# A change to a kernel

A Trainium2 kernel in raw Bass. Each change is traced through the code before it is run; then its result is given, and at the end why.

## The inputs

From the reference program:

~~~python
D_MODEL = 1024
BATCH = 1
SEQ = 512
DEPTH = 2
GRID_W = 64
Q_BLOCK = 128
ROPE_THETA = 10000.0
EPS = 1e-6
GQA_HEADS = 8
GQA_KV_HEADS = 2
GQA_GROUP = GQA_HEADS // GQA_KV_HEADS
GQA_HEAD_DIM = 64
GQA_WIDTH = GQA_HEADS * GQA_HEAD_DIM
GQA_KV_WIDTH = GQA_KV_HEADS * GQA_HEAD_DIM
MLA_HEADS = 8
MLA_Q_RANK = 256
MLA_KV_RANK = 128
MLA_NOPE_DIM = 64
MLA_ROPE_DIM = 32
MLA_V_DIM = 64
MLA_QK_DIM = MLA_NOPE_DIM + MLA_ROPE_DIM
MLA_WIDTH = MLA_HEADS * MLA_V_DIM
MIX_WIDTH = GQA_WIDTH + MLA_WIDTH
IN_SIZES = (GQA_WIDTH, GQA_KV_WIDTH, GQA_KV_WIDTH, MLA_Q_RANK, MLA_KV_RANK + MLA_ROPE_DIM)
IN_WIDTH = sum(IN_SIZES)
IN_OFFSETS = tuple(int(v) for v in np.cumsum(IN_SIZES)[:-1])
MEM_TOKENS = 256
MEM_HEADS = 4
MEM_HEAD_DIM = 128
MEM_WIDTH = MEM_HEADS * MEM_HEAD_DIM
N_EXPERTS = 16
EXPERT_FF = 512
EC_CAPACITY_FACTOR = 2
CTX_LEN = 256
N_GROUPS = 4
GROUP_W = D_MODEL // N_GROUPS
HEAD_DIM = 64
N_HEADS = GROUP_W // HEAD_DIM
NA_WIN_ROWS = 8
NA_WIN_COLS = 16
def setup_inputs(seed=0):
    out = dict(first_inputs(seed))
    for name, value in second_inputs(seed + 1).items():
        if name != "x":
            out[name + "_2"] = value
    return out
def setup_inputs(seed=0):
    import zlib
    import numpy as np
    out = dict(_drawn_inputs(seed))
    spreads = {}
    factors = {'gqa_q_norm': 3.982,
     'gqa_k_norm': 3.686,
     'mla_q_norm': 3.524,
     'out_norm_gqa': 2.927,
     'out_norm_mla': 3.155,
     'ln_mem': 8.0,
     'ln_mem_kv': 8.0,
     'ln_ffn': 3.695,
     'ln_final': 2.809,
     'norm1_g_2': 7.996,
     'norm2_g_2': 4.569,
     'na_rpb_2': 41.251,
     'sgu_ln_g_2': 8.0,
     'sgu_ln_b_2': 8.0,
     'sgu_b_2': 8.0,
     'diff_lq1_2': 8.0,
     'diff_lk1_2': 8.0,
     'diff_lq2_2': 8.0,
     'diff_lk2_2': 8.0,
     'diff_subln_g_2': 64.0,
     'final_g_2': 9.061}
    for name, (base, spread) in spreads.items():
        noise = np.random.default_rng([zlib.crc32(name.encode()), seed]).standard_normal(out[name].shape)
        drawn = base * np.exp(spread * noise) if base else spread * noise
        out[name] = __import__('jax').numpy.asarray(drawn.astype(out[name].dtype))
    for name, factor in factors.items():
        out[name] = (out[name] * factor).astype(out[name].dtype)
    return out
~~~

## The kernel

This version passes the check below. Parts that the changes do not touch are left out, as marked.

~~~python
import math
from contextlib import ExitStack
import numpy as np
import concourse.bass as bass
from concourse import mybir
from concourse.alu_op_type import AluOpType as ALU
F32 = mybir.dt.float32
F32R = mybir.dt.float32r
ACT = mybir.ActivationFunctionType
AX = mybir.AxisListType.X
ADD, MUL, SUB, MAX = ALU.add, ALU.mult, ALU.subtract, ALU.max
P = 128
D = 1024
KD = D // P
T = 512
TB = T // P
CT = 256
L = 2
# ... lines 19 to 22 left out
EXPERTS, CAP, FF = 16, 64, 512
# ... lines 24 to 31 left out
TURN, VALUES = 3, 5
# ... lines 33 to 114 left out
    slots = np.tile(np.arange(CAP, dtype=f), (P, 1))
# ... lines 116 to 143 left out
BLOCKS = {}
# ... lines 145 to 151 left out
    lead, (rows, cols) = a.shape[:-2], a.shape[-2:]
    parts = []
# ... lines 154 to 159 left out
ENGINES = ("tensor_step", "vector_step", "scalar_step", "pool_step")
class Steps:
    def __init__(self, known, sems):
        self.known, self.sems, self.at = known, sems, {}
    def put(self, key, value):
        assert key not in self.at, key
        self.at[key] = value
    def after(self, key):
        sem, value = self.known[key] if self.known is not None else ("tensor_step", 1)
        return self.sems[sem], value
class Done:
    def __init__(self, steps, name):
        self.steps, self.name, self.count = steps, name, 0
    def __call__(self, *keys):
        self.count += 1
        for key in keys:
            self.steps.put(key, (self.name, self.count))
        return self.steps.sems[self.name], 1
    def meet(self, name):
# ... lines 179 to 182 left out
        return [(self.steps.sems[o], value) for o, value in others if value > 0]
class Ring:
    def __init__(self, steps, name, slots):
        self.steps, self.name, self.slots, self.n, self.owner, self.former = steps, name, slots, 0, {}, None
    def take(self, key):
        slot = self.n % len(self.slots)
        self.n += 1
        self.former = self.free(self.owner[slot]) if slot in self.owner else None
# ... lines 191 to 199 stand in the diff
    ctx = ExitStack()
    with ctx:
        def sem(name):
            return ctx.enter_context(nc.semaphore(name))
        tensor_step, vector_step, scalar_step, pool_step = (sem(n) for n in ENGINES)
        sems = dict(zip(ENGINES, (tensor_step, vector_step, scalar_step, pool_step)))
        st = Steps(known, sems)
        after = st.after
# ... lines 208 to 215 left out
        def sb(name, n, dtype=F32, stack=ctx):
            return stack.enter_context(nc.sbuf_tensor(name, [P, n], dtype))
# ... lines 218 to 220 left out
        X = sb("x", KD * T)[:, :].rearrange("p (k t) -> p k t", k=KD)
# ... lines 222 to 225 left out
        def rounded(name, at, n):
            with ExitStack() as place:
                if at:
                    sb(f"below_{name}", at, stack=place)
# ... lines 230 to 236 stand in the diff
        def v1(name, l=None, k=0, rows=P):
            c = V1[name if l is None else (name, l)] + k
            return vec1[0:rows, c:c + 1]
        class Carve:
# ... lines 241 to 253 left out
            def rounded(self, name, *dims):
                at = self.at
                self(*dims)
# ... lines 257 to 264 stand in the diff
            chunks.append((key, src, dims))
        def packed(key, name, lead, i, *dims):
            at, n = BLOCKS[name][i]
# ... lines 268 to 351 left out
        for n, key in enumerate(load_order):
# ... lines 353 to 362 left out
            if is_ff(key):
                splits += 1
                if splits > 2:
                    for z in range(2):
# ... lines 367 to 377 stand in the diff
        def turned(S, u):
            return S["PT"][u[4]] if isinstance(S["PT"], list) else S["PT"]
# ... lines 380 to 411 left out
        LAM = [c(8) for _ in range(L)]
# ... lines 413 to 415 left out
        for l in range(L):
            c = Carve(base2)
            H = c(KD, T + CT)
# ... lines 419 to 428 left out
            b = dict(H=H, YG=Y2, **{n: c.rounded(f"na_{n}{l}", 2, T + CT) for n in ("QH", "QL", "KH", "KL")}, V=c(6, 256),
                     MASK=com["AC"].slots[0], ZERO=com["AC"].slots[1][:, 0:1], BM=Ring(st, "BM" + t, com["SQ"].slots), **com)
            b.update(paired(c, t, T + CT, 4, (2, 2), [com["N"]]))
# ... lines 432 to 440 stand in the diff
            c = Carve(base2 + 2 * KD * (T + CT))
            b.update(H=c(KD, T + CT), **common(c, f".ff{l}", 2, 2))
# ... lines 443 to 448 left out
        def units(kind, l, pairs, blocks, heads=2):
            return [(kind, l, j, q, h) for j in pairs for q in range(blocks) for h in range(heads)]
# ... lines 451 to 453 left out
            return [pu + (h,) for h in range(1 if pu[0] == "x" else 2)]
        NG = 4 * TB
# ... lines 456 to 463 stand in the diff
            sems[name] = sem(name)
            st.put(key, (name, 16))
            return sems[name]
        small = {key: small_sem(key) for key in [("mats",), ("vec1",), ("vec2",), ("ctx",)]
# ... lines 468 to 479 left out
        def _(eng):
# ... lines 481 to 506 left out
            def tile(key, lhs, rhs, n=T, rows=P, free=(), ring=PB, needs=()):
                o = ring.take(key)[0:rows, 0:n]
                if ring.former:
                    eng.wait_ge(*after(ring.former))
                for k, (a, b) in enumerate(zip(lhs, rhs)):
                    if needs:
                        eng.wait_ge(*after(needs[k]))
                    i = mm(o, a, b, k == 0, k == len(lhs) - 1)
                i.then_inc(*done(("out", key), *free))
            def norm_sum(tag, S, k, nk, ones, n=T, ring=PO):
# ... lines 517 to 533 left out
                i.then_inc(*done(S["SQ"].free((tag, k)), *((("out", ("ms", tag)),) if k == nk - 1 else ())))
            def norm_sums(tag, S, ks, nk, ones, n=T, ring=PO):
                for k in ks:
# ... lines 537 to 551 stand in the diff
                    if PO.former:
# ... lines 553 to 559 stand in the diff
                for c in range(blocks):
                    for h, u in enumerate(us):
                        i = mm(o[rows * h:rows * h + rows, q * P:(q + 1) * P], V(u, c), turned(S, u).get(u)[:, c, :], c == 0, c == blocks - 1)
                i.then_inc(*done(*[turned(S, u).free(u) for u in us], *((("out", okey),) if last else ())))
# ... lines 564 to 568 left out
            def shares(okey, S, nq, heads):
                eng.wait_ge(*after(("rs", okey)))
                o = take_bank(("rb", okey))
                r = S["RS"].get(okey)
                rows = P // heads
                for q in range(nq):
                    for h in range(heads):
                        i = mm(o[rows * h:rows * h + rows, q * P:(q + 1) * P], r[:, q * heads + h:q * heads + h + 1].broadcast_to([P, rows]), mat("ident"))
                i.then_inc(*done(("out", ("rb", okey)), S["RS"].free(okey)))
            def attend_blocks(pus, S, score, V, blocks, okey, nq, between=None, turn_lag=1, value_lag=2):
                for i in range(len(pus) + value_lag):
# ... lines 580 to 586 left out
                    if value_lag <= i:
                        pu = pus[i - value_lag]
                        us = heads_of(pu)
                        last = pu[3] == nq(pu) - 1
# ... lines 591 to 609 stand in the diff
                if l == 0:
# ... lines 611 to 678 left out
                        tile(("S", u), [S["QM"].get((l, h))[0:QK, q * P:q * P + P]], [S["KM"].get((l, h))[0:QK, :]],
                             free=(S["QM"].free((l, h)), S["KM"].free((l, h))) if q == TB - 1 else ())
# ... lines 681 to 720 left out
                H = S["H"]
# ... lines 722 to 730 left out
                    tile(("S", pu + (0,)), [S["QT"][:, j, q * P:q * P + P]], [S["KT"][:, j, :]], n=CT)
# ... lines 732 to 744 left out
                H = S["H"]
# ... lines 746 to 890 left out
            for l in range(L):
                S = B["four", l]
                H = S["H"]
# ... lines 894 to 988 left out
                def beside(g):
                    return lambda i: out_proj(g, range(2 * i - 2, 2 * i)) if 1 <= i <= KD // 2 else None
# ... lines 991 to 1007 left out
                S = B["df", l]
# ... lines 1009 to 1041 stand in the diff
                S = B["ff", l]
                parts = (("", slice(0, T), T, "n2x"), ("c", slice(T, T + CT), CT, "n2c"))[:1 + both]
# ... lines 1044 to 1079 left out
        def _(eng):
# ... lines 1081 to 1087 left out
            def squares(tag, S, srcs, n=T, needs=None):
                for k, a in enumerate(srcs):
                    if needs:
                        eng.wait_ge(*after(needs(k)))
                    r, key = (S["AC"], tag) if k == 0 and summed_first(tag) else (S["SQ"], (tag, k))
                    s = r.take(key)
                    if r.former:
                        eng.wait_ge(*after(r.former))
                    act(s[:, 0:n], a, ACT.Square).then_inc(*done(("sq", tag, k)))
# ... lines 1097 to 1105 left out
            def copy(dst, key, src, *keys, ring=PB, **k):
                eng.wait_ge(*after(("out", key)))
                act(dst, src, **k).then_inc(*done(ring.free(key), *keys))
            def keys_down(u, S, blocks):
                ring = turned(S, u)
                pt = ring.take(u)
                if ring.former:
                    eng.wait_ge(*after(ring.former))
                for part in range(0, blocks, 4):
                    n = min(4, blocks - part)
                    key = ("T", u, part)
                    eng.wait_ge(*after(("out", key)))
                    act(pt[:, part:part + n, :], PB.get(key)[:, 0:n * P].rearrange("p (c q) -> p c q", c=n)).then_inc(*done(PB.free(key), ("pt", u, part)))
# ... lines 1119 to 1133 left out
            def shares(okey, S, nq):
                b = S["RB"].take(okey)
                if S["RB"].former:
                    eng.wait_ge(*after(S["RB"].former))
                copy(b[:, 0:nq * P], ("rb", okey), PB.get(("rb", okey))[:, 0:nq * P], ("rbc", okey))
            def attend_blocks(pus, S, one, blocks, okey, nq, between=None, turn_lag=1, value_lag=2):
                for i in range(len(pus) + value_lag):
                    if between:
                        between(i)
                    if turn_lag <= i < len(pus) + turn_lag and len(heads_of(pus[i - turn_lag])) == 2:
                        keys_down(heads_of(pus[i - turn_lag])[0], S, blocks(pus[i - turn_lag]))
                    if i < len(pus):
# ... lines 1146 to 1159 stand in the diff
                S = B["mix", l]
                H, tag = S["H"], ("mix", l)
# ... lines 1162 to 1164 left out
                def high(t):
                    eng.wait_ge(*after(("rope", l, t)))
                    act(S["H5R"][:, t, :], S["TA"].get(("g", l, t))).then_inc(*done(("high5", l, t)))
# ... lines 1168 to 1229 left out
                H = S["H"]
# ... lines 1231 to 1317 left out
            for l in range(L):
                both = l == 0
                S = B["four", l]
                H = S["H"]
# ... lines 1322 to 1396 left out
                def na_exps(pu):
# ... lines 1398 to 1402 left out
                    for u in heads_of(pu):
                        eng.wait_ge(*after(("nb", u)))
                        p, at = S["PR"].get(u), 2 * pu[3] + u[4]
                        src = p if pu[0] == "n" else PB.get(("Sc", u))[:, 0:CT]
                        act(p if pu[0] == "n" else p[:, 0:CT], src, ACT.Exp, bias=S["ST"].get(u)[:, 0:1], scale=-1.0,
                            accum_out=r[:, at:at + 1]).then_inc(*done(*((PB.free(("Sc", u)),) if pu[0] == "nc" else ()), S["ST"].free(u), ("e", u)))
                attend_blocks(na_blocks(l), S, na_exps, lambda pu: 6 if pu[0] == "n" else 2, okey, lambda pu: TB if pu[0] == "n" else 2)
                for other in meet(("df", l)):
                    eng.wait_ge(*other)
# ... lines 1412 to 1467 stand in the diff
                S = B["ff", l]
                def high(n):
                    kind, s, i = order[n]
# ... lines 1471 to 1475 left out
                    act(a, weights[slot_of[key]][:, :]).then_inc(*done(("high", key)))
# ... lines 1477 to 1515 left out
        def _(eng):
# ... lines 1517 to 1537 left out
            def apply(tag, S, src, dst, gains, names, n=T, ring=PO, frees=()):
                y = rstd(tag, S, ring, n)
                for k in range(len(src)):
                    keys = names(k) + ((S["Y"].free(tag),) if k == len(src) - 1 else ()) + (tuple(frees[k]) if frees else ())
                    stt(dst[k], src[k], gains(k), y, MUL, MUL).then_inc(*done(*keys))
# ... lines 1543 to 1548 left out
                    eng.tensor_reduce(s[:, 0:1], PB.get(("S", u))[:, 0:n], AX, MAX, negate=True).then_inc(*done(("nb", u)))
            def keys_down(u, S, blocks):
                ring = turned(S, u)
                pt = ring.take(u)
                if ring.former:
                    eng.wait_ge(*after(ring.former))
                for part in range(0, blocks, 4):
                    n = min(4, blocks - part)
                    key = ("T", u, part)
                    eng.wait_ge(*after(("out", key)))
                    eng.tensor_copy(pt[:, part:part + n, :], PB.get(key)[:, 0:n * P].rearrange("p (c q) -> p c q", c=n)).then_inc(*done(PB.free(key), ("pt", u, part)))
# ... lines 1560 to 1566 stand in the diff
                eng.wait_ge(*after(("rbc", okey)))
                tt(dst, PO.get(okey)[:, 0:w], S["RB"].get(okey)[:, 0:w], MUL).then_inc(*done(PO.free(okey), S["RB"].free(okey), key))
                eng.wait_ge(vector_step, done.count)
            def attend_blocks(pus, S, first, blocks, okey, nq, dst, between=None, turn_lag=1, value_lag=2):
                for i in range(len(pus) + value_lag + 1):
# ... lines 1572 to 1579 left out
                    if turn_lag <= i < len(pus) + turn_lag:
                        pu = pus[i - turn_lag]
# ... lines 1582 to 1612 stand in the diff
                for other in meet(tag):
# ... lines 1614 to 1648 left out
                R, E, K = slice(64, 96), slice(96, 128), S["KR"]
# ... lines 1650 to 1685 left out
                H = S["H"]
# ... lines 1687 to 1693 left out
                H = S["H"]
# ... lines 1695 to 1714 left out
                E = slice(0, EXPERTS)
# ... lines 1716 to 1831 left out
            for l in range(L):
# ... lines 1833 to 1923 left out
                def na_tops(pu):
                    for u in heads_of(pu):
# ... lines 1926 to 1933 left out
                            eng.tensor_reduce(s[:, 0:1], PB.get(("Sc", u))[:, 0:CT], AX, ALU.min).then_inc(*done(("nb", u)))
# ... lines 1935 to 1937 left out
                        eng.tensor_tensor_reduce(p[:, 0:T], PB.get(("S", u)), S["BM"].get(u), 1.0, 3.0e38, ADD, ALU.min,
                                                 s[:, 0:1]).then_inc(*done(PB.free(("S", u)), S["BM"].free(u)))
                        eng.wait_ge(vector_step, done.count)
                        eng.wait_ge(*after(("out", ("Sc", u))))
                        eng.tensor_tensor_reduce(p[:, T:T + CT], PB.get(("Sc", u))[:, 0:CT], S["ZERO"].broadcast_to([P, CT]), 1.0, s[:, 0:1], ADD, ALU.min,
                                                 s[:, 0:1]).then_inc(*done(PB.free(("Sc", u)), ("nb", u)))
                def beside(g):
                    return lambda i: add_out(g, range(2 * i - 2, 2 * i)) if 1 <= i <= KD // 2 else None
                attend_blocks(na_blocks(l), S, na_tops, lambda pu: 6 if pu[0] == "n" else 2, okey, lambda pu: TB if pu[0] == "n" else 2,
                              lambda pu: (S["YG"][:, pu[2], 0:T], ("y2", l, 1, pu[2], 0)) if pu[0] == "n" else (S["YG"][:, pu[2], T:T + CT], ("y2", l, 1, pu[2], 1)),
                              beside(2))
                for other in meet(("df", l)):
# ... lines 1950 to 2014 stand in the diff
                S = B["ff", l]
                def low(n):
                    kind, s, i = order[n]
# ... lines 2018 to 2021 left out
                    eng.wait_ge(*after(("high", key)))
# ... lines 2023 to 2053 left out
        def _(eng):
# ... lines 2055 to 2063 left out
                eng.tensor_tensor(a, S[ring].get(rkey)[0:rows, :], tab_c[0:rows, :], MUL).then_inc(*done(("ta", rkey)))
# ... lines 2065 to 2072 left out
                        eng.tensor_tensor(a, a, S["SQ"].get((tag, k))[:, 0:n], ADD).then_inc(*done(S["SQ"].free((tag, k)), *((("summed", tag),) if k == KD - 2 else ())))
# ... lines 2074 to 2085 left out
                    eng.tensor_tensor(q, q, S["TAB"][64:96, 2, :], MUL).then_inc(*done(("qc", l, h)))
# ... lines 2087 to 2103 left out
            for l in range(L):
# ... lines 2105 to 2128 left out
                for n in range(len(us)):
                    if n + 1 < len(us):
                        fetch(n + 1)
                    eng.wait_ge(*after(("bl", us[n])))
                    b = S["BM"].get(us[n])
                    eng.tensor_tensor(b, S["MASK"], b, SUB).then_inc(*done(("bm", us[n])))
                    eng.wait_ge(pool_step, done.count)
                for other in meet(("df", l)):
# ... lines 2137 to 2144 stand in the diff
                        cosine(("dqr", l, n, j), (l, n, j), S, S["TAB"][:, 0, :])
                add_squares(S, [(("n2x", l), T), (("n2c", l), CT)][:2 - l])
# ... lines 2147 to 2154 left out
    one = np.zeros((P, N1), f)
    two = np.zeros((P, N2), f)
    def put(dst, at, a):
        dst[:, at:at + a.shape[1]] = a
# ... lines 2159 to 2200 left out
    _, steps = program(None)
# ... lines 2202 to 2205 left out
~~~

## The check

Each version is built for the chip and then run in the instruction-level simulator with its race detector on. The run must end, and the outputs must be finite and agree with the reference within bounds. A version can fail by a data race, a semaphore race, a deadlock, NaN or inf, wrong values, a read of memory that it has not written, or a refusal by the build. The simulator fills memory that was never written with NaN and refuses most reads of bytes that still belong to an earlier tile. The race detector takes semaphore waits and drains, with what follows from them, as order. Queue order serves between TensorE's matmuls and transposes, except in the row-tile case below; on another engine it does not order a compute instruction's write after an earlier compute instruction's read, whatever the distance. It also counts as data races, when nothing orders them, two engines on one PSUM bank and 32-partition quadrant, reads included; two matmuls from different row tiles of one tiling mode into one bank and quadrant; and two Pool instructions in which different Q7 cores both read or both write the same 16 partitions, the cores being counted from each operand's start partition. A wait on an engine's compute instruction covers its earlier compute instructions. Most reads of SBUF or PSUM bytes last written under another tensor's name are refused, padding included.

## Change 1, to the kernel above

~~~diff
--- before.py
+++ after.py
@@ -191,9 +191,20 @@
         self.owner[slot] = key
         self.steps.put(("slot", self.name, key), slot)
         return self.slots[slot]
+    def take_pair(self, key):
+        self.n += self.n % 2
+        slot = self.n % len(self.slots)
+        self.n += 2
+        formers = [self.free(self.owner[i]) for i in (slot, slot + 1) if i in self.owner]
+        self.owner[slot] = self.owner[slot + 1] = key
+        self.steps.put(("slot", self.name, key), slot)
+        return self.pairs[slot // 2], formers
     def get(self, key):
         known = self.steps.known
         return self.slots[0 if known is None else known[("slot", self.name, key)]]
+    def get_pair(self, key):
+        known = self.steps.known
+        return self.pairs[0 if known is None else known[("slot", self.name, key)] // 2]
     def free(self, key):
         return ("free", self.name, key)
 def build(nc, A, known):
@@ -230,7 +241,8 @@
                 return sb(name, n, F32R, stack=place)
         HH, HL, *HIDS = [rounded(name, KEPT + i * KD * (T + CT), KD * (T + CT))[:, :].rearrange("p (k t) -> p k t", k=KD)
                          for i, name in enumerate(("tokens_high", "tokens_low", "hidden_0", "hidden_1"))]
-        banks = [ctx.enter_context(nc.psum_tensor(f"bank_{i}", [P, 512], F32)) for i in range(8)]
+        pairs = [ctx.enter_context(nc.psum_tensor(f"banks_{i}", [P, 1024], F32)) for i in range(4)]
+        banks = [pairs[i // 2][:, 512 * (i % 2):512 * (i % 2) + 512] for i in range(8)]
         def mat(name, k=P, m=P):
             i = MATS.index(name) * P
             return mats[0:k, i:i + m]
@@ -257,8 +269,9 @@
                 return self.shaped(rounded(name, at, self.at - at)[:, :], dims)
             def ring(self, name, n, *dims):
                 return Ring(st, name, [self(*dims) for _ in range(n)])
-        PB = Ring(st, "PB", [b[:, :] for b in banks[0:6]])
-        PO = Ring(st, "PO", [b[:, :] for b in banks[6:8]])
+        PB = Ring(st, "PB", banks[0:6])
+        PB.pairs = [p[:, :] for p in pairs[0:3]]
+        PO = Ring(st, "PO", banks[6:8])
         W = Ring(st, "W", [w[:, :] for w in weights])
         chunks = []
         def chunk(key, src, *dims):
@@ -367,11 +380,9 @@
                         holder[4 + 2 * ((splits - 1) % 2) + z] = SPLIT[key[1]].free(key)
         used = []
         def common(c, tag, sq=3, sums=1):
-            return dict(SQ=c.ring("SQ" + tag, sq, T), Y=c.ring("Y" + tag, 2, T), N=c(T), AC=c.ring("AC" + tag, sums, T))
+            parts = dict(SQ=c.ring("SQ" + tag, sq, T), Y=c.ring("Y" + tag, 2, T), N=c(T), SUMS=c(sums, T))
+            return dict(parts, AC=Ring(st, "AC" + tag, [parts["SUMS"][:, i, :] for i in range(sums)]))
         summed_first = lambda tag: tag[0] in ("mem", "moe", "fin1", "fin2", "n2x", "n2c") or tag in (("mix", 1), ("n1x", 1), ("n1c", 1))
-        def attention(c, tag, nk, p_slots, t_slots):
-            return dict(PR=c.ring("PR" + tag, p_slots, nk), PT=c.ring("PT" + tag, t_slots, nk // P, P),
-                        ST=c.ring("ST" + tag, 6, 16))
         def paired(c, tag, nk, p_slots, t_slots, spread=None):
             return dict(RB=Ring(st, "RB" + tag, spread) if spread else c.ring("RB" + tag, 1, T), RS=c.ring("RS" + tag, 3, 8), PR=c.ring("PR" + tag, p_slots, nk),
                         PT=[c.ring(f"PT{h}" + tag, n, nk // P, P) for h, n in enumerate(t_slots)], ST=c.ring("ST" + tag, 6, 1))
@@ -432,9 +443,10 @@
             B["na", l] = b
             c = Carve(base3)
             t = f".df{l}"
-            b = dict(H=H, YG=Y2, Q=c(T + CT), KZ=c(4, T + CT), V=c(6, 256), TAB=c(2, T),
-                     QR=c.ring("QR" + t, 1, T), TA=c.ring("TA" + t, 1, T), TBB=c(T), **com)
-            b.update(attention(c, t, T + CT, 4, 4))
+            b = dict(H=H, YG=Y2, **{n: c.rounded(f"df_{n}{l}", 2, T + CT) for n in ("QH", "QL", "KH", "KL")}, V=c(6, 256), TAB=com["SUMS"],
+                     QR=Ring(st, "QR" + t, com["SQ"].slots), TA=c.ring("TA" + t, 1, T), TBB=c(T), **com)
+            b.update(RB=c.ring("RB" + t, 1, T), RS=c.ring("RS" + t, 3, 8), PR=c.ring("PR" + t, 4, T + CT),
+                     PT=c.ring("PT" + t, 3, 6, P), ST=c.ring("ST" + t, 6, 8))
             B["df", l] = b
             c = Carve(base2 + 4 * KD * (T + CT))
             b = dict(HH=HH, HL=HL, HID=Ring(st, f"HID{l}", HIDS), RT=c.ring(f"RT{l}", 2, T + CT))
@@ -456,8 +468,13 @@
         PREP_AT = [NG - 4, NG - 2] + [NG + 4 * j + 2 * h for j in range(3) for h in range(2)]
         def na_blocks(l):
             return blocks_of("n", l, range(2), TB) + (blocks_of("nc", l, range(2), 2) if l == 0 else [])
-        def df_units(l, j):
-            return units("d", l, [j], TB) + (units("dc", l, [j], 2) if l == 0 else [])
+        def df_units(l):
+            return [u for j in range(2) for u in units("d", l, [j], TB) + (units("dc", l, [j], 2) if l == 0 else [])]
+        DF_LAG, DF_POST = 2, 6
+        def df_ends(u):
+            return u[4] == 1 and u[3] == (TB if u[0] == "d" else 2) - 1
+        def df_okey(u):
+            return ("o" + u[0], u[1], u[2])
         block = ctx.enter_context(nc.Block())
         def small_sem(key):
             name = "load_" + "_".join(str(x) for x in key)
@@ -537,15 +554,23 @@
                     norm_sum(tag, S, k, nk, ones, n, ring)
             def turn(u, S, blocks, ready="p"):
                 eng.wait_ge(*after((ready, u)))
-                pk = (u, 0) if u[0] in ("d", "dc") else u
-                p = S["PR"].get(pk)
+                p = S["PR"].get(u)
                 for part in range(0, blocks, 4):
                     o = PB.take(("T", u, part))
                     if PB.former:
                         eng.wait_ge(*after(PB.former))
                     for c in range(part, min(part + 4, blocks)):
                         i = tr(o[:, (c - part) * P:(c - part + 1) * P], p[:, c * P:(c + 1) * P])
-                    i.then_inc(*done(("out", ("T", u, part)), *((S["PR"].free(pk),) if part + 4 >= blocks else ())))
+                    i.then_inc(*done(("out", ("T", u, part)), *((S["PR"].free(u),) if part + 4 >= blocks else ())))
+            def turn_wide(u, S, blocks):
+                eng.wait_ge(*after(("p", u)))
+                p = S["PR"].get((u, 0))
+                o, formers = PB.take_pair(("T", u))
+                for former in formers:
+                    eng.wait_ge(*after(former))
+                for c in range(blocks):
+                    i = tr(o[:, c * P:(c + 1) * P], p[:, c * P:(c + 1) * P])
+                i.then_inc(*done(("out", ("T", u)), S["PR"].free((u, 0))))
             def values(us, S, V, blocks, okey, first, last, q):
                 if first:
                     PO.take(okey)
@@ -553,7 +578,7 @@
                         eng.wait_ge(*after(PO.former))
                 o = PO.get(okey)
                 for u in us:
-                    for part in range(0, blocks, 4):
+                    for part in range(0, blocks, 4) if u[0] not in ("d", "dc") else (0,):
                         eng.wait_ge(*after(("pt", u, part)))
                 n = len(us)
                 rows = P // n
@@ -591,19 +616,6 @@
                         values(us, S, V, blocks(us[0]), okey(pu), pu[3] == 0, last, pu[3])
                         if last:
                             shares(okey(pu), S, nq(pu), len(us))
-            def attend(us, S, score, V, blocks, okey, nq, between=None, turn_lag=TURN, value_lag=VALUES):
-                for i in range(len(us) + value_lag):
-                    if between:
-                        between(i)
-                    if i < len(us):
-                        score(us[i])
-                    if turn_lag <= i < len(us) + turn_lag:
-                        turn(us[i - turn_lag], S, blocks(us[i - turn_lag]))
-                    if value_lag <= i:
-                        u = us[i - value_lag]
-                        heads = 1 if u[0] == "x" else 2
-                        if u[4] == heads - 1:
-                            values(us[i - value_lag - heads + 1:i - value_lag + 1], S, V, blocks(u), okey(u), u[3] == 0, u[3] == nq(u) - 1, u[3])
             for l in range(L):
                 S = B["mix", l]
                 H, tag = S["H"], ("mix", l)
@@ -1009,33 +1021,61 @@
                 project_rows("dv", "w_dv", 6)
                 wdq = weight(("w_dq", l))
                 wdk = weight(("w_dk", l))
-                def df_score(u):
+                def df_score(u, half):
                     kind, _, j, q, h = u
-                    for half in range(2):
-                        z = S["KZ"][:, 2 * h + half, :]
+                    for n in ("dq", "dk"):
+                        for key in [(n + "l", l, j, i) for i in range(2) if kind == "d" or i]:
+                            if both or n == "dk" or key[3] == 0:
+                                eng.wait_ge(*after(key))
+                    o, formers = PB.take_pair(("S", u, half))
+                    for former in formers:
+                        eng.wait_ge(*after(former))
+                    z = 2 * h + half
+                    r = slice(32 * z, 32 * z + 32)
+                    at = q * P + (0 if kind == "d" else T)
+                    for n, (a, b) in enumerate((("QH", "KH"), ("QH", "KL"), ("QL", "KH"))):
+                        lhs = S[a][r, j, at:at + P]
                         if kind == "d":
-                            lhs = [S["Q"][:, q * P:q * P + P]]
-                            tile(("S", u, half), lhs, [z[:, 0:T]])
-                            tile(("Sc", u, half), lhs, [z[:, T:T + CT]], n=CT)
-                        else:
-                            tile(("Sc", u, half), [S["Q"][:, T + q * P:T + q * P + P]], [z[:, T:T + CT]], n=CT)
-                for j in range(2):
-                    project("dq", "w_dq", [j], both, True, wdq)
-                    project("dk", "w_dk", [j], True, True, wdk)
-                    for n in ("dq", "dk"):
-                        eng.wait_ge(*after(("dqr", l, n, j)))
-                        tile(("drot", l, n, j), [mat("rot_diff")], [S["QR"].get((l, n, j))])
-                    for key in [("dqc", l, j, i) for i in range(1 + both)]:
-                        eng.wait_ge(*after(key))
-                    for key in [("dkc", l, j, i) for i in range(2)]:
-                        eng.wait_ge(*after(key))
-                    attend(df_units(l, j), S, df_score,
-                           lambda u, c: S["V"][:, c + (TB if u[0] == "dc" else 0), 64 * (2 * u[2] + u[4]):64 * (2 * u[2] + u[4]) + 64],
-                           lambda u: 6 if u[0] == "d" else 2, lambda u: ("o" + u[0], l, u[2]), lambda u: TB if u[0] == "d" else 2,
-                           beside(1) if j == 0 else None, 2, 3)
+                            mm(o[:, 0:T], lhs, S[b][r, j, 0:T], n == 0, n == 2)
+                        c = T if kind == "d" else 0
+                        i = mm(o[:, c:c + CT], lhs, S[b][r, j, T:T + CT], n == 0, n == 2)
+                    i.then_inc(*done(("out", ("S", u, half))))
+                def df_turn(n, j):
+                    eng.wait_ge(*after(("dqr", l, n, j)))
+                    tile(("drot", l, n, j), [mat("rot_diff")], [S["QR"].get((l, n, j))])
+                def df_norm(j):
                     norm_sums(("od", l, j), S, range(1), 1, "head64", ring=PB)
                     if both:
                         norm_sums(("odc", l, j), S, range(1), 1, "head64", CT, PB)
+                project("dq", "w_dq", [0], both, True, wdq)
+                project("dk", "w_dk", [0], True, True, wdk)
+                df_turn("dq", 0)
+                project("dq", "w_dq", [1], both, True, wdq)
+                df_turn("dk", 0)
+                project("dk", "w_dk", [1], True, True, wdk)
+                df_turn("dq", 1)
+                us = df_units(l)
+                for i in range(len(us) + DF_LAG + 1):
+                    if i == 0:
+                        df_turn("dk", 1)
+                    beside(1)(i)
+                    if i == len(us) // 2 + DF_POST:
+                        df_norm(0)
+                    if i < len(us):
+                        df_score(us[i], 0)
+                    if DF_LAG <= i < len(us) + DF_LAG:
+                        u = us[i - DF_LAG]
+                        turn_wide(u, S, 6 if u[0] == "d" else 2)
+                    if i < len(us):
+                        df_score(us[i], 1)
+                    if DF_LAG < i and us[i - DF_LAG - 1][4] == 1:
+                        u = us[i - DF_LAG - 1]
+                        values([u[:4] + (h,) for h in range(2)], S,
+                               lambda u, c: S["V"][:, c + (TB if u[0] == "dc" else 0), 64 * (2 * u[2] + u[4]):64 * (2 * u[2] + u[4]) + 64],
+                               6 if u[0] == "d" else 2, df_okey(u), u[3] == 0, df_ends(u), u[3])
+                        if df_ends(u):
+                            shares(df_okey(u), S, u[3] + 1, 2)
+                df_norm(1)
                 out_proj(3)
                 norm_pairs(2, l, S, range(KD - 2, KD))
                 meet(("ff", l))
@@ -1146,14 +1186,6 @@
                         one(pus[i])
                     if value_lag <= i and pus[i - value_lag][3] == nq(pus[i - value_lag]) - 1:
                         shares(okey(pus[i - value_lag]), S, nq(pus[i - value_lag]))
-            def attend(us, S, one, blocks, between=None, turn_lag=TURN):
-                for i in range(len(us) + turn_lag):
-                    if between:
-                        between(i)
-                    if i >= turn_lag:
-                        keys_down(us[i - turn_lag], S, blocks(us[i - turn_lag]))
-                    if i < len(us):
-                        one(us[i])
             exp_set()
             squares(("mix", 0), B["mix", 0], [X[:, k, :] for k in range(KD)], needs=lambda k: ("xin", k // 2))
             for l in range(L):
@@ -1412,56 +1444,72 @@
                 S = B["df", l]
                 for c in range(6):
                     copy(S["V"][:, c, :], ("dv", l, c), PB.get(("dv", l, c))[:, 0:256], ("dvc", l, c))
-                eng.wait_ge(*after(("dz", l)))
-                def df_one(u):
-                    kind = u[0]
-                    eng.wait_ge(*after(("nb", u)))
-                    s = S["ST"].get(u)
-                    for half in range(2):
-                        p = S["PR"].take((u, half))
-                        if S["PR"].former:
-                            eng.wait_ge(*after(S["PR"].former))
-                        b = s[:, 4 + half:5 + half]
-                        if kind == "d":
-                            act(p[:, 0:T], PB.get(("S", u, half)), ACT.Exp, bias=b, scale=32 ** -0.5, accum_out=s[:, 6 + 2 * half:7 + 2 * half]).then_inc(*done(PB.free(("S", u, half))))
-                            act(p[:, T:T + CT], PB.get(("Sc", u, half))[:, 0:CT], ACT.Exp, bias=b, scale=32 ** -0.5, accum_out=s[:, 7 + 2 * half:8 + 2 * half]).then_inc(*done(PB.free(("Sc", u, half)), *((("e", u),) if half else ())))
-                        else:
-                            act(p[:, 0:CT], PB.get(("Sc", u, half))[:, 0:CT], ACT.Exp, bias=b, scale=32 ** -0.5, accum_out=s[:, 6 + half:7 + half]).then_inc(*done(PB.free(("Sc", u, half)), *((("e", u),) if half else ())))
-                for j in range(2):
-                    if both:
-                        if j:
-                            eng.wait_ge(*after(("out", ("odc", l, 0))))
-                        r = S["QR"].take((l, "dq", j))
-                        if S["QR"].former:
-                            eng.wait_ge(*after(S["QR"].former))
-                        copy(r, ("dq", l, j), PB.get(("dq", l, j)), ("dqr", l, "dq", j))
-                        copy(S["Q"][:, T:T + CT], ("dq", l, j, "c"), PB.get(("dq", l, j, "c"))[:, 0:CT], ("dqc", l, j, 1))
-                    else:
-                        r = S["QR"].take((l, "dq", j))
-                        if S["QR"].former:
-                            eng.wait_ge(*after(S["QR"].former))
-                        copy(r, ("dq", l, j), PB.get(("dq", l, j)), ("dqr", l, "dq", j))
-                    r = S["QR"].take((l, "dk", j))
+                def df_raw(n, j):
+                    r = S["QR"].take((l, n, j))
                     if S["QR"].former:
                         eng.wait_ge(*after(S["QR"].former))
-                    copy(r, ("dk", l, j), PB.get(("dk", l, j)), ("dqr", l, "dk", j))
-                    key = ("dk", l, j, "c")
-                    eng.wait_ge(*after(("out", key)))
-                    if j:
-                        eng.wait_ge(*after(("out", ("od", l, 0))))
-                        if both:
-                            eng.wait_ge(*after(("out", ("odc", l, 0))))
-                    for z in range(4):
-                        act(S["KZ"][32 * z:32 * z + 32, z, T:T + CT], PB.get(key)[32 * z:32 * z + 32, 0:CT]).then_inc(*done(*((PB.free(key), ("dkc", l, j, 1)) if z == 3 else ())))
-                        eng.wait_ge(scalar_step, done.count)
-                    attend(df_units(l, j), S, df_one, lambda u: 6 if u[0] == "d" else 2, None, 2)
-                    eng.wait_ge(*after(("out", ("od", l, j))))
-                    squares(("od", l, j), S, [PO.get(("od", l, j))])
+                    scale = 32 ** -0.5 if n == "dq" else 1.0
+                    copy(r, (n, l, j), PB.get((n, l, j)), ("dqr", l, n, j), scale=scale)
+                    if both or n == "dk":
+                        key = (n, l, j, "c")
+                        eng.wait_ge(*after(("out", key)))
+                        act(S["QH" if n == "dq" else "KH"][:, j, T:T + CT], PB.get(key)[:, 0:CT], scale=scale).then_inc(*done((n + "h", l, j, 1)))
+                def df_high(n, j):
+                    eng.wait_ge(*after(("drope", l, n, j)))
+                    act(S["QH" if n == "dq" else "KH"][:, j, 0:T], S["TA"].get((l, n, j))).then_inc(*done((n + "h", l, j, 0)))
+                def df_exp(u, half):
+                    n = T + CT if u[0] == "d" else CT
+                    if u[3] == u[4] == half == 0:
+                        S["RS"].take(df_okey(u))
+                        if S["RS"].former:
+                            eng.wait_ge(*after(S["RS"].former))
+                    eng.wait_ge(*after(("nb", u, half)))
+                    p = S["PR"].take((u, half))
+                    if S["PR"].former:
+                        eng.wait_ge(*after(S["PR"].former))
+                    s = S["ST"].get(u)
+                    at = 2 * u[3] + u[4]
+                    total = s[:, 2:3] if half else S["RS"].get(df_okey(u))[:, at:at + 1]
+                    act(p[:, 0:n], PB.get_pair(("S", u, half))[:, 0:n], ACT.Exp, bias=s[:, half:half + 1],
+                        accum_out=total).then_inc(*done(PB.free(("S", u, half)), ("e", u, half)))
+                def df_down(u):
+                    n = 6 if u[0] == "d" else 2
+                    pt = S["PT"].take(u)
+                    if S["PT"].former:
+                        eng.wait_ge(*after(S["PT"].former))
+                    eng.wait_ge(*after(("out", ("T", u))))
+                    act(pt[:, 0:n, :], PB.get_pair(("T", u))[:, 0:n * P].rearrange("p (c q) -> p c q", c=n)).then_inc(*done(PB.free(("T", u)), ("pt", u, 0)))
+                def df_squares(j):
+                    for i in range(1 + both):
+                        cols = (slice(0, T), slice(T, T + CT))[i]
+                        squares((("od", "odc")[i], l, j), S, [S["YG"][:, j, cols]], (T, CT)[i], lambda k: ("od2", l, j, i))
+                def df_roots(j):
                     root(("od", l, j), S, PB)
                     if both:
-                        eng.wait_ge(*after(("out", ("odc", l, j))))
-                        squares(("odc", l, j), S, [PO.get(("odc", l, j))[:, 0:CT]], CT)
                         root(("odc", l, j), S, PB, CT)
+                tiles4 = [(n, j) for j in range(2) for n in ("dq", "dk")]
+                for t in range(5):
+                    if t < 4:
+                        df_raw(*tiles4[t])
+                    if 1 <= t:
+                        df_high(*tiles4[t - 1])
+                us = df_units(l)
+                for i in range(len(us) + DF_LAG + 1):
+                    if i == len(us) // 2 + DF_POST - 1:
+                        df_squares(0)
+                    if i == len(us) // 2 + DF_POST:
+                        df_roots(0)
+                    if i < len(us):
+                        df_exp(us[i], 0)
+                    if DF_LAG <= i < len(us) + DF_LAG:
+                        df_down(us[i - DF_LAG])
+                    if i < len(us):
+                        df_exp(us[i], 1)
+                    if DF_LAG < i and df_ends(us[i - DF_LAG - 1]):
+                        u = us[i - DF_LAG - 1]
+                        shares(df_okey(u), S, u[3] + 1)
+                df_squares(1)
+                df_roots(1)
                 mod_squares(2, l, S, both)
                 for other in meet(("ff", l)):
                     eng.wait_ge(*other)
@@ -1560,7 +1608,7 @@
             def shares(okey, S, us):
                 for u in us:
                     eng.wait_ge(*after(("e", u)))
-                r = S["RS"].get(okey)[:, 0:len(us)]
+                r = S["RS"].get(okey)
                 eng.reciprocal(r, r).then_inc(*done(("rs", okey)))
             def out_scaled(okey, S, w, dst, key):
                 eng.wait_ge(*after(("out", okey)))
@@ -1582,31 +1630,9 @@
                         if pu[3] == nq(pu) - 1:
                             shares(okey(pu), S, [u for q in range(nq(pu)) for u in heads_of(pu[:3] + (q,))])
                         keys_down(heads_of(pu)[-1], S, blocks(pu))
-            def share(u, S, n):
-                s = S["ST"].get(u)
-                eng.wait_ge(*after(("e", u)))
-                eng.reciprocal(s[:, 3:4], s[:, 2:3]).then_inc(*done())
-                eng.wait_ge(vector_step, done.count)
-                p = S["PR"].get(u)[:, 0:n]
-                ts(p, p, s[:, 3:4], None, MUL).then_inc(*done(("p", u), S["ST"].free(u)))
-            def attend(us, S, first, second, between=None, lag=1):
-                for i in range(len(us) + lag):
-                    if between:
-                        between(i)
-                    if i < len(us):
-                        first(us[i])
-                    if i >= lag:
-                        second(us[i - lag])
             def add_x(stage, m, key):
                 eng.wait_ge(*after(("out", key)))
                 tt(X[:, m, :], X[:, m, :], PB.get(key), ADD).then_inc(*done(PB.free(key), ("x", stage, m)))
-            def rope(key, rkey, S, tab_s, dst, rows=P, keys=(), ring="QR"):
-                eng.wait_ge(*after(("out", key)))
-                tt(S["TBB"][0:rows, :], PB.get(key)[0:rows, :], tab_s[0:rows, :], MUL).then_inc(*done(PB.free(key)))
-                eng.wait_ge(vector_step, done.count)
-                eng.wait_ge(*after(("ta", rkey)))
-                tt(dst, S["TA"].get(rkey)[0:rows, :], S["TBB"][0:rows, :], ADD).then_inc(*done(S["TA"].free(rkey), S[ring].free(rkey), *keys))
-                eng.wait_ge(vector_step, done.count)
             for l in range(L):
                 S = B["mix", l]
                 H, tag = S["H"], ("mix", l)
@@ -1950,65 +1976,68 @@
                     eng.wait_ge(*other)
                 S = B["df", l]
                 eng.wait_ge(*after(("tab2", l)))
-                eng.wait_ge(*after(("dz", l)))
-                def df_top(u):
-                    kind = u[0]
-                    s = S["ST"].take(u)
-                    if S["ST"].former:
-                        eng.wait_ge(*after(S["ST"].former))
-                    for half in range(2):
-                        if kind == "d":
-                            eng.wait_ge(*after(("out", ("S", u, half))))
-                            eng.tensor_reduce(s[:, 2 * half:2 * half + 1], PB.get(("S", u, half)), AX, MAX).then_inc(*done())
-                        eng.wait_ge(*after(("out", ("Sc", u, half))))
-                        at = 2 * half + 1 if kind == "d" else half
-                        eng.tensor_reduce(s[:, at:at + 1], PB.get(("Sc", u, half))[:, 0:CT], AX, MAX).then_inc(*done())
-                    eng.wait_ge(vector_step, done.count)
-                    if kind == "d":
-                        eng.tensor_reduce(s[:, 10:12], s[:, 0:4].rearrange("p (a b) -> p a b", a=2), AX, MAX).then_inc(*done())
-                        eng.wait_ge(vector_step, done.count)
-                        ts(s[:, 4:6], s[:, 10:12], -(32 ** -0.5), None, MUL).then_inc(*done(("nb", u)))
-                    else:
-                        ts(s[:, 4:6], s[:, 0:2], -(32 ** -0.5), None, MUL).then_inc(*done(("nb", u)))
-                def df_share(u):
-                    kind = u[0]
-                    n = T + CT if kind == "d" else CT
-                    s = S["ST"].get(u)
-                    eng.wait_ge(*after(("e", u)))
-                    if kind == "d":
-                        eng.tensor_reduce(s[:, 12:14], s[:, 6:10].rearrange("p (a b) -> p a b", a=2), AX, ADD).then_inc(*done())
-                        eng.wait_ge(vector_step, done.count)
-                        eng.reciprocal(s[:, 14:16], s[:, 12:14]).then_inc(*done())
-                        eng.wait_ge(vector_step, done.count)
-                    else:
-                        eng.reciprocal(s[:, 14:16], s[:, 6:8]).then_inc(*done())
-                        eng.wait_ge(vector_step, done.count)
-                    tt(s[:, 15:16], s[:, 15:16], LAM[l][:, 4:5], MUL).then_inc(*done())
-                    eng.wait_ge(vector_step, done.count)
-                    p, q = S["PR"].get((u, 0))[:, 0:n], S["PR"].get((u, 1))[:, 0:n]
-                    ts(p, p, s[:, 14:15], None, MUL).then_inc(*done())
-                    eng.wait_ge(vector_step, done.count)
-                    stt(p, q, s[:, 15:16], p, MUL, ADD).then_inc(*done(("p", u), S["ST"].free(u), S["PR"].free((u, 1))))
-                for j in range(2):
-                    if j:
-                        eng.wait_ge(*after(("out", ("od", l, 0))))
-                    rope(("drot", l, "dq", j), (l, "dq", j), S, S["TAB"][:, 1, :], S["Q"][:, 0:T], keys=(("dqc", l, j, 0),))
-                    key, rkey = ("drot", l, "dk", j), (l, "dk", j)
+                tiles4 = [(n, j) for j in range(2) for n in ("dq", "dk")]
+                def df_rope(n, j):
+                    key, a = ("drot", l, n, j), S["TA"].get((l, n, j))
                     eng.wait_ge(*after(("out", key)))
                     tt(S["TBB"], PB.get(key), S["TAB"][:, 1, :], MUL).then_inc(*done(PB.free(key)))
                     eng.wait_ge(vector_step, done.count)
-                    eng.wait_ge(*after(("ta", rkey)))
-                    for z in range(4):
-                        r = slice(32 * z, 32 * z + 32)
-                        tt(S["KZ"][r, z, 0:T], S["TA"].get(rkey)[r, :], S["TBB"][r, :], ADD).then_inc(*done(*((S["TA"].free(rkey), S["QR"].free(rkey), ("dkc", l, j, 0)) if z == 3 else ())))
-                        eng.wait_ge(vector_step, done.count)
-                    attend(df_units(l, j), S, df_top, df_share, beside(1) if j == 0 else None)
-                    def post(br, n, cols, i):
-                        apply((br, l, j), S, [PO.get((br, l, j))[:, 0:n]], [S["YG"][:, j, cols]], lambda k: LAM[l][:, 5:6],
-                              lambda k: (("y2", l, 3, j, i),), n=n, ring=PB, frees=[(PO.free((br, l, j)),)])
-                    post("od", T, slice(0, T), 0)
-                    if both:
-                        post("odc", CT, slice(T, T + CT), 1)
+                    eng.wait_ge(*after(("ta", (l, n, j))))
+                    tt(a, a, S["TBB"], ADD).then_inc(*done(("drope", l, n, j), S["QR"].free((l, n, j))))
+                    eng.wait_ge(vector_step, done.count)
+                def df_low(n, j):
+                    high, low = [S[("Q" if n == "dq" else "K") + x] for x in "HL"]
+                    if both or n == "dk":
+                        key = (n, l, j, "c")
+                        eng.wait_ge(*after((n + "h", l, j, 1)))
+                        stt(low[:, j, T:T + CT], PB.get(key)[:, 0:CT], 32 ** -0.5 if n == "dq" else 1.0, high[:, j, T:T + CT], MUL, SUB).then_inc(*done(PB.free(key), (n + "l", l, j, 1)))
+                    eng.wait_ge(*after((n + "h", l, j, 0)))
+                    tt(low[:, j, 0:T], S["TA"].get((l, n, j)), high[:, j, 0:T], SUB).then_inc(*done((n + "l", l, j, 0), S["TA"].free((l, n, j))))
+                def df_top(u, half):
+                    if half == 0:
+                        s = S["ST"].take(u)
+                        if S["ST"].former:
+                            eng.wait_ge(*after(S["ST"].former))
+                    s = S["ST"].get(u)
+                    key = ("S", u, half)
+                    eng.wait_ge(*after(("out", key)))
+                    eng.tensor_reduce(s[:, half:half + 1], PB.get_pair(key)[:, 0:T + CT if u[0] == "d" else CT], AX, MAX, negate=True).then_inc(*done(("nb", u, half)))
+                def df_join(u):
+                    n = T + CT if u[0] == "d" else CT
+                    s, at = S["ST"].get(u), 2 * u[3] + u[4]
+                    eng.wait_ge(*after(("e", u, 1)))
+                    eng.reciprocal(s[:, 3:4], s[:, 2:3]).then_inc(*done())
+                    eng.wait_ge(vector_step, done.count)
+                    stt(s[:, 4:5], s[:, 3:4], S["RS"].get(df_okey(u))[:, at:at + 1], LAM[l][:, 4:5], MUL, MUL).then_inc(*done())
+                    eng.wait_ge(vector_step, done.count)
+                    p, q = S["PR"].get((u, 0))[:, 0:n], S["PR"].get((u, 1))[:, 0:n]
+                    stt(p, q, s[:, 4:5], p, MUL, ADD).then_inc(*done(("p", u), S["ST"].free(u), S["PR"].free((u, 1))))
+                def df_post(j):
+                    for i in range(1 + both):
+                        y = S["YG"][:, j, (slice(0, T), slice(T, T + CT))[i]]
+                        apply((("od", "odc")[i], l, j), S, [y], [y], lambda k: LAM[l][:, 5:6], lambda k: (("y2", l, 3, j, i),), n=(T, CT)[i], ring=PB)
+                for n, j in tiles4:
+                    df_rope(n, j)
+                    df_low(n, j)
+                us = df_units(l)
+                for i in range(len(us) + DF_LAG + 2):
+                    beside(1)(i)
+                    if i < len(us):
+                        df_top(us[i], 0)
+                    if 1 <= i <= len(us):
+                        u = us[i - 1]
+                        df_join(u)
+                        if df_ends(u):
+                            shares(df_okey(u), S, [])
+                    if i == len(us) // 2 + DF_POST:
+                        df_post(0)
+                    if i < len(us):
+                        df_top(us[i], 1)
+                    if DF_LAG + 1 < i and df_ends(us[i - DF_LAG - 2]):
+                        u = us[i - DF_LAG - 2]
+                        c = int(u[0] == "dc")
+                        out_scaled(df_okey(u), S, (T, CT)[c], S["YG"][:, u[2], (slice(0, T), slice(T, T + CT))[c]], ("od2", l, u[2], c))
+                df_post(1)
                 add_out(3)
                 for other in meet(("ff", l)):
                     eng.wait_ge(*other)
@@ -2137,8 +2166,6 @@
                     eng.wait_ge(*other)
                 S = B["df", l]
                 eng.dma_start(S["TAB"], A["k_tabs"].rearrange("p (a t) -> p a t", a=6)[:, 4:6, :]).then_inc(small[("tab2", l)], 16)
-                eng.memset(S["KZ"], 0.0).then_inc(*done(("dz", l)))
-                eng.wait_ge(pool_step, done.count)
                 eng.wait_ge(*after(("tab2", l)))
                 for j in range(2):
                     for n in ("dq", "dk"):
~~~

### Trace

1. Hunks in order.
- Ring gains `take_pair`/`get_pair`.
- PSUM becomes four [P,1024] tensors; `banks` are slices of them, and PB gets three pairs.
- `common` makes AC from the new `SUMS`. `attention` goes.
- The df carve gets rounded QH/QL/KH/KL, TAB on SUMS, QR on the SQ slots, and RB, RS (3 x 8), PR 4, PT 3, ST 6 x 8.
- `df_units` spans both j.
- PE: `turn_wide`, new `df_score`, a merged loop. `attend` goes.
- ACT: `df_raw`, `df_high`, `df_exp`, `df_down`, squares and roots.
- DVE: `shares` drops its `[:, 0:len(us)]`; `share`, `rope` and `attend` go; `df_rope`, `df_low`, `df_top`, `df_join`, `df_post` come.
- Pool loses the KZ memset and its key "dz".

2. `take_pair`: can a mix of single takes and pairs lose an owner? `self.n += self.n % 2` skips one slot and leaves its owner recorded. `formers` collects the owners of both slots. PB has 6 slots, so a pair never wraps. A later `take` in either half finds the pair's key, and `free` of that key is put once (exp or down). The waits are complete.

3. Banks in `df_score`: for kind d, columns 0:512 go to the first bank and T:T+CT = 512:768 to the second; each matmul stays in one bank. Flags `n == 0` open each bank separately. For dc the output is columns 0:256 of the first bank. Transposes c = 0..5 also stay within 128-column pieces of one bank.

4. Row tiles: z = 2h+half gives starts 0, 32, 64, 96. Could different row tiles meet in one bank? The halves take different pairs, and reuse of a pair waits on `PB.free(("S", u, half))`, incremented by the exp, which follows `nb` and so the matmul. Ordered by semaphore.

5. Score operands: `df_score` waits on the "l" keys. `df_low` waits on the "h" keys first, so both high and low are covered. For l=1, dq has no context part, and `if both or n == "dk" or key[3] == 0` skips that absent key. The bank of (n,l,j,"c") is read by ACT, then by DVE after "h", and is freed by DVE. No overlap.

6. Prologue deadlock: TA has one slot. Pool's cosine for dk0 needs `TA.free` of dq0, from `df_low`, which needs `df_high(dq,0)`. ACT issues that after `df_raw(dk,0)`, whose projection PE issued earlier. PE's drot dk0 may need the bank of dq0c, freed by `df_low(dq,0)`, which depends only on earlier PE work. dk1c may need dk0c: `df_low(dk,0)` needs drot dk0, already issued, and ACT's `df_raw(dq,1)`, already projected. No cycle.

7. Main loop, l=0 (24 units). PE at i: score(i,0), turn(i-2), score(i,1), values(i-3). PR: exp(2,0) takes the slot of (u0,0), freed by turn(0) at i=2, which needs join(0) (DVE i=1) and a pair freed by DVE's `add_out` at i=2. PT: down(u3) at i=5 needs the slot of u0, freed by values at i=4. j=0 ends at unit 11: values i=14, `out_scaled` i=15, squares i=17, norm i=18. For l=1: unit 7, i=11, squares i=13, norm i=14. All advance.

8. Shared memory. QR lies on the SQ slots: `df_squares` writes SQ after ACT waited on every "drope", and DVE waited for the drot output and "ta" before that, so PE and Pool reads are done. TAB lies on SUMS: the next AC writes come after the same waits. On entry, `meet(("df", l))` orders the NA readers of MASK and ZERO before the DMA. These aliases close.

9. `df_join`: e(u,1) covers e(u,0) on ACT. s3 = 1/sum2, s4 = s3 * sum1 * LAM, then p + s4*q. Division by sum1 comes later through RS. Each step waits on `vector_step`. The algebra holds; the memory in ST is all written (columns 0,1 by top, 2 by exp, 3,4 here).

10. `shares` on DVE: `r = S["RS"].get(okey)`, then `eng.reciprocal(r, r)`, now over all 8 columns. Which columns were written? `at = 2 * u[3] + u[4]`. For d: q 0..3, h 0..1, columns 0..7, all written. For dc: q 0..1, columns 0..3 only. Ring order in l=0: ("od",0,0) slot 0, ("odc",0,0) slot 1, ("od",0,1) slot 2, ("odc",0,1) slot 0. Slot 1 is first taken by odc, so its columns 4..7 have no writer in this phase before the reciprocal reads them.

11. Does a line close it? No printed memset touches RS. The same function serves `attend_blocks`. NA with l=0 takes n0, n1, nc0: nc0 sits in slot 2 with `r[:, at:at+1]` for at = 0..3 only. One-head "x" blocks with nq = TB also fill only 4 columns. The removed `[:, 0:len(us)]` was what kept these reads to written columns. PE's `shares` uses only `q * heads + h`, so the garbage does not reach an output, yet the read itself takes place.

12. What lies in those bytes? They belong to regions carved again for each phase. They may be unwritten, be left under a rounded tensor's name such as na_QH0 (refused), or hold older data under the same tensor's name (tolerated). The Carve lines and base addresses are left out, so this cannot be fixed; the read happens at several distinct places.

13. Operands: `df_top` reduces 768 fp32 of PSUM on DVE. `df_low`'s stt has one PSUM input. Exp reads PSUM on ACT. All legal. The removed "dz" waits have no printed user left.

14. PSUM conflicts: top then exp on one pair are ordered by "nb", and turn then down by "out". In `df_post`, YG is rewritten after ACT's squares through PE and root. Closed.

15. Weighing: the only open item is the widened reciprocal over RS columns 4..7, met first at the earliest block with 4 columns. The forecast is a refused or uninitialised read. It would pass only if every such place happens to hold finite older data under the same name.

Verdict before the run: it reads memory that it has not written, or goes out of bounds (chance of passing: 42 in 100).

### Result

The version passed the check. It also gave the right result on a Trainium2 chip.

## Why change 1 passed

A near version deadlocked:

~~~text
DeadlockException: Deadlock detected!
simulate(): machine quiescent with 6 timeline(s) still parked — deadlock:
  Core 0: DVE waits for PE, PE waits for DVE.
  Core 0: DVE is stuck at I-22975 (TensorReduce, kernel.py:2004): tensor_step (Sem100) is 1266 and must be >= 1267. PE I-8936 (Matmult, kernel.py:521) would add 1, but comes 6 instructions after I-8930, where PE is stuck; 583 more instructions would add to it.
  Core 0: PE is stuck at I-8930 (EventSemaphore, just before kernel.py:521): vector_step (Sem101) is 1231 and must be >= 1245. DVE I-22975 (TensorReduce, kernel.py:2004) would add 1, but DVE is stuck at it; 726 more instructions would add to it.
[cut]
~~~

From that version to this one:

~~~diff
--- before.py
+++ after.py
@@ -471,5 +471,5 @@
         def df_units(l):
             return [u for j in range(2) for u in units("d", l, [j], TB) + (units("dc", l, [j], 2) if l == 0 else [])]
-        DF_LAG, DF_POST = 2, (5, 6, 7, 8)
+        DF_LAG, DF_POST = 2, 6
         def df_ends(u):
             return u[4] == 1 and u[3] == (TB if u[0] == "d" else 2) - 1
@@ -1060,5 +1060,5 @@
                         df_turn("dk", 1)
                     beside(1)(i)
-                    if i == len(us) // 2 + DF_POST[1]:
+                    if i == len(us) // 2 + DF_POST:
                         df_norm(0)
                     if i < len(us):
@@ -1496,7 +1496,7 @@
                 us = df_units(l)
                 for i in range(len(us) + DF_LAG + 1):
-                    if i == len(us) // 2 + DF_POST[0]:
+                    if i == len(us) // 2 + DF_POST - 1:
                         df_squares(0)
-                    if i == len(us) // 2 + DF_POST[2]:
+                    if i == len(us) // 2 + DF_POST:
                         df_roots(0)
                     if i < len(us):
@@ -2030,4 +2030,6 @@
                         if df_ends(u):
                             shares(df_okey(u), S, [])
+                    if i == len(us) // 2 + DF_POST:
+                        df_post(0)
                     if i < len(us):
                         df_top(us[i], 1)
@@ -2036,8 +2038,4 @@
                         c = int(u[0] == "dc")
                         out_scaled(df_okey(u), S, (T, CT)[c], S["YG"][:, u[2], (slice(0, T), slice(T, T + CT))[c]], ("od2", l, u[2], c))
-                    if i == len(us) // 2 + DF_POST[3]:
-                        df_post(0)
-                if len(us) // 2 + DF_POST[3] >= len(us) + DF_LAG + 2:
-                    df_post(0)
                 df_post(1)
                 add_out(3)
~~~

The tightest place is the trip where `df_norm(0)` runs (i = 18 for l = 0, 14 for l = 1). It takes a pair of PB: both banks in l = 0; one in l = 1, after which `self.n += self.n % 2` skips the other. PE then takes pairs for score half 0, `turn_wide` and score half 1. PB has three pairs, so half 1 returns to the norm's pair and must wait for its release. The release comes from `df_post(0)` on DVE, through `apply`, which needs ACT's `df_roots(0)`. This version puts the roots before `df_exp(us[i], 0)` and `df_post(0)` before `df_top(us[i], 1)` in that same trip, so the release never depends on the score that waits for it.

The near version had roots at +7 and post at +8, after `df_top(..., 1)`. DVE at TensorReduce I-22975 waits for PE I-8936. PE, stuck at I-8930 six instructions earlier, needs `vector_step` 1245 and has 1231. Six matmuls fit one "d" score: three products, two column pieces. The message does not name the keys, but kernel.py:2004 is the `tensor_reduce` of `df_top`, and PE waits for `vector_step`, while the pairs of scores and turns are freed by ACT. By the ring count the pair is that of half 1 at +6.

The deciding rule comes from the code: engine order plus ring reuse. The message confirms the cycle.

The trace in hindsight. Step 7 ran this loop, placed norm at i = 18 and i = 14 correctly, and ended "All advance". It followed PR and PT and named one PB pair, but never counted PB's takes in the norm's trip. Four pair takes against three pairs, with the release issued by DVE, show where the order matters, and the printed lines `if i == len(us) // 2 + DF_POST:` before `df_top(us[i], 1)` close it.

Steps 10 to 12 and 15 rested the forecast on the wider `eng.reciprocal(r, r)`. The count is right: "dc" writes columns 0 to 3 and the reciprocal covers 8. The passing version still has that read. What was assumed is that those bytes are unwritten or under another name; step 12 admitted that this could not be fixed, yet the forecast leaned on it. The pass shows that the simulator accepted the read; PE's `r[:, q * heads + h:q * heads + h + 1]` never uses those columns for "dc".

To carry over. When a change puts a side task's takes into a ring that a pipelined loop already uses up in each trip, count takes to the next reuse of the same slot, and check that the releasing engine issues the release before any instruction that needs the reusing one.
